# A change to a kernel

A Trainium2 kernel in Tile for eight cores. Each change is traced through the code before it is run; then its result is given, and at the end why.

## The inputs

From the reference program:

~~~python
D_MODEL = 1024
BATCH = 1
SEQ = 2048
DEPTH = 2
CTX_LEN = 256
GRID_W = 64
Q_BLOCK = 128
ROPE_THETA = 10000.0
EPS = 1e-6
MLA_HEADS = 6
MLA_Q_RANK = 256
MLA_KV_RANK = 128
MLA_NOPE = 64
MLA_ROPE = 32
MLA_V = 64
MLA_WIDTH = MLA_HEADS * MLA_V
GQA_HEADS = 6
GQA_KV_HEADS = 2
GQA_HEAD_DIM = 64
GQA_WIDTH = GQA_HEADS * GQA_HEAD_DIM
CONV_CH = 256
CONV_K = 31
MIX_WIDTH = MLA_WIDTH + GQA_WIDTH + CONV_CH
L_MLA_KV = 0
L_MLA_KR = L_MLA_KV + MLA_KV_RANK
L_GQA_K = L_MLA_KR + MLA_ROPE
L_GQA_V = L_GQA_K + GQA_KV_HEADS * GQA_HEAD_DIM
KV_COLS = L_GQA_V + GQA_KV_HEADS * GQA_HEAD_DIM
OFF_MLA_Q = 0
OFF_KV = OFF_MLA_Q + MLA_Q_RANK
OFF_GQA_Q = OFF_KV + KV_COLS
OFF_CONV = OFF_GQA_Q + GQA_WIDTH
OFF_GATE = OFF_CONV + 2 * CONV_CH
IN_COLS = OFF_GATE + MIX_WIDTH
kernel_name = "hybrid_mla_gqa_conformer_dit"
_drawn_inputs = setup_float32
def setup_float32(seed: int = 0) -> dict:
    key = jax.random.key(0)
    ks = jax.random.split(key, 24)
    f32 = jnp.float32
    nrm = lambda k, shape, s: jax.random.normal(k, shape, f32) * s
    L, D = DEPTH, D_MODEL
    return {
        'x': nrm(ks[0], (BATCH, SEQ, D), 1.0),
        'c': nrm(ks[1], (BATCH, D), 1.0),
        'ctx': nrm(ks[2], (BATCH, CTX_LEN, D), 1.0),
        'c_ctx': nrm(ks[3], (D,), 1.0),
        'norm_w': 1.0 + nrm(ks[4], (L, D), 0.05),
        'w_mod': nrm(ks[5], (L, D, 3 * D), 0.5 * D ** -0.5),
        'b_mod': nrm(ks[6], (L, 3 * D), 0.02),
        'w_in': nrm(ks[7], (L, D, IN_COLS), D ** -0.5),
        'mla_q_norm': 1.0 + nrm(ks[8], (L, MLA_Q_RANK), 0.05),
        'mla_w_uq': nrm(ks[9], (L, MLA_Q_RANK, MLA_HEADS * (MLA_NOPE + MLA_ROPE)), MLA_Q_RANK ** -0.5),
        'mla_kv_norm': 1.0 + nrm(ks[10], (L, MLA_KV_RANK), 0.05),
        'mla_w_ukv': nrm(ks[11], (L, MLA_KV_RANK, MLA_HEADS * (MLA_NOPE + MLA_V)), MLA_KV_RANK ** -0.5),
        'gqa_q_norm': 1.0 + nrm(ks[12], (L, GQA_HEAD_DIM), 0.05),
        'gqa_k_norm': 1.0 + nrm(ks[13], (L, GQA_HEAD_DIM), 0.05),
        'conv_dw_w': nrm(ks[14], (L, CONV_K, CONV_CH), CONV_K ** -0.5),
        'conv_dw_b': nrm(ks[15], (L, CONV_CH), 0.02),
        'conv_ln_w': 1.0 + nrm(ks[16], (L, CONV_CH), 0.05),
        'conv_ln_b': nrm(ks[17], (L, CONV_CH), 0.02),
        'conv_pw_w': nrm(ks[18], (L, CONV_CH, CONV_CH), CONV_CH ** -0.5),
        'conv_pw_b': nrm(ks[19], (L, CONV_CH), 0.02),
        'w_out': nrm(ks[20], (L, MIX_WIDTH, D), MIX_WIDTH ** -0.5),
        'final_norm_w': 1.0 + nrm(ks[21], (D,), 0.05),
    }
def setup_float32(seed=0):
    import zlib
    import numpy as np
    out = dict(_drawn_inputs(seed))
    spreads = {}
    factors = {'ctx': 8.0,
     'c_ctx': 7.48,
     'norm_w': 8.0,
     'b_mod': 6.087,
     'mla_q_norm': 8.0,
     'mla_w_uq': 4.122,
     'mla_kv_norm': 8.0,
     'gqa_q_norm': 8.0,
     'gqa_k_norm': 8.0,
     'conv_dw_b': 8.0,
     'conv_ln_w': 8.0,
     'conv_ln_b': 8.0,
     'conv_pw_b': 8.0}
    for name, (base, spread) in spreads.items():
        noise = np.random.default_rng([zlib.crc32(name.encode()), seed]).standard_normal(out[name].shape)
        drawn = base * np.exp(spread * noise) if base else spread * noise
        out[name] = __import__('jax').numpy.asarray(drawn.astype(out[name].dtype))
    for name, factor in factors.items():
        out[name] = (out[name] * factor).astype(out[name].dtype)
    return out
def setup_inputs():
    return {k: jnp.asarray(v).astype(jnp.bfloat16) for k, v in setup_float32(0).items()}
~~~

## The kernel

This version passes the check below. Parts that the changes do not touch are left out, as marked.

~~~python
import numpy as np
import concourse.bass as bass
from concourse import mybir
from concourse.masks import make_identity
F32, F16, BF16 = mybir.dt.float32, mybir.dt.float16, mybir.dt.bfloat16
AF, ALU, AX = mybir.ActivationFunctionType, mybir.AluOpType, mybir.AxisListType
ALL = ("core_a", "core_b", "hbm")
GROUPS = [list(range(8))]
EPS = 1e-6
KONE = 64.0
def input_shard_spec():
    return {
        "x": (None, ALL, None),
        "ctx": (None, ALL, None),
        "w_mod": (None, None, ALL),
    }
def _rope_tables():
    tab = np.zeros((8, 3, 128, 192), np.float32)
    def cs(dim, row, col):
        half = dim // 4
        fr = 10000.0 ** (-np.arange(half, dtype=np.float64) / half)
        ar, ac = row[:, None] * fr[None], col[:, None] * fr[None]
        c = np.concatenate([np.cos(ar), np.cos(ar), np.cos(ac), np.cos(ac)], 1)
        s = np.concatenate([-np.sin(ar), np.sin(ar), -np.sin(ac), np.sin(ac)], 1)
        return c, s
    for r in range(8):
        for t in range(2):
            pos = r * 256 + t * 128 + np.arange(128)
            c, s = cs(32, pos // 64, pos % 64)
            tab[r, t, :, 0:32], tab[r, t, :, 32:64] = c, s
            c, s = cs(64, pos // 64, pos % 64)
            tab[r, t, :, 64:128], tab[r, t, :, 128:192] = c, s
        tab[r, 2, :, 0:32] = 1.0
        tab[r, 2, :, 64:128] = 1.0
    return tab.reshape(24, 128, 192)
TILES = [(0, 128), (128, 128), (256, 32)]
def kernel(tc, ins, outs):
    nc = tc.nc
    out = outs[0]
    V, S, P, T, SY = nc.vector, nc.scalar, nc.gpsimd, nc.tensor, nc.sync
    pid = nc.partition_id()
    from contextlib import ExitStack
    es = ExitStack()
    with es:
        cst = es.enter_context(tc.sbuf_pool(name="cst", bufs=1))
        wp = es.enter_context(tc.sbuf_pool(name="wp", bufs=1))
        st = es.enter_context(tc.sbuf_pool(name="st", bufs=2))
        kp = es.enter_context(tc.sbuf_pool(name="kp", bufs=1))
        dr = es.enter_context(tc.tile_pool(name="dr", bufs=1, space=bass.MemoryType.DRAM))
        pp = es.enter_context(tc.psum_pool(name="pp", bufs=2))
        cnt = [0]
        def ps_mm(dtype=F32, free=512):
            cnt[0] += 1
            return pp.tile([128, free], dtype, name=f"mm{cnt[0]}", tag="mm", bufs=3)
        def ps_st():
            cnt[0] += 1
            return pp.tile([128, 512], F32, name=f"st{cnt[0]}", tag="st", bufs=3)
        def ps_o(dtype=F32, free=512):
            cnt[0] += 1
            return pp.tile([128, free], dtype, name=f"po{cnt[0]}", tag="po", bufs=2)
        SLOT = {}
        for nm in ("xhat", "xb0", "xb1", "xb2", "gb0", "gb1", "ob"):
            SLOT[nm] = ("big4", 4096, 3)
        for nm in ("kv", "sq", "qb", "sqq", "q32", "ropeA", "ropeB", "gq", "gk", "h32", "otmp", "cx", "c32", "z", "junk", "ccv"):
            SLOT[nm] = ("mid", 2560, 8)
        for nm in ("th", "zz", "scp"):
            SLOT[nm] = ("sm", 1280, 5)
        for nm in ("h0", "h1", "KS0", "KS1", "pt"):
            SLOT[nm] = ("A", 4608, 5)
        def stage():
            t = stile([128, 2048], F16, "stg")
            return [t[:, q * 768:(q + 1) * 768].rearrange("p (h d) -> p h d", h=6) for q in range(2)]
        SLOT["stg"] = SLOT["diag"] = ("big4", 4096, 3)
        SLOT["fw"] = ("big4", 4096, 3)
        def stile(shape, dtype, tag, bufs=None):
            cnt[0] += 1
            if tag in SLOT:
                slot, size, bufs = SLOT[tag]
                es_ = mybir.dt.size(dtype)
                free = int(np.prod(shape[1:]))
                t = st.tile([128, size // es_], dtype, name=f"{tag}{cnt[0]}", tag=slot, bufs=bufs)
                v = t[0:shape[0], 0:free]
                if len(shape) == 3:
                    v = v.rearrange("p (a b) -> p a b", b=shape[2])
                return v
            return st.tile(shape, dtype, name=f"{tag}{cnt[0]}", tag=tag, bufs=bufs)
        id32 = cst.tile([128, 128], F32, name="id32")
        id16 = cst.tile([128, 128], F16, name="id16")
        idb = cst.tile([128, 128], BF16, name="idb")
# ... lines 90 to 92 left out
        mhalf = cst.tile([128, 16], F32, name="mhalf")
        V.memset(mhalf[:], -0.5)
        vecc = cst.tile([16, 128], BF16, name="vecc")
        S.dma_start(out=vecc[0:8, :], in_=ins["c"][:, :].flatten().rearrange("(r p) -> r p", p=128))
        S.dma_start(out=vecc[8:16, :], in_=ins["c_ctx"][:].rearrange("(r p) -> r p", p=128))
        vec = cst.tile([86, 128], BF16, name="vec")
        row = {}
        at = 0
        for nm, n in (("norm_w", 16), ("b_mod", 48), ("mla_q_norm", 4),
                      ("mla_kv_norm", 2), ("conv_dw_b", 4), ("conv_ln_w", 4), ("conv_ln_b", 4), ("conv_pw_b", 4)):
            ap = ins[nm]
            flat = ap[:] if len(ap.shape) == 1 else ap[:, :].flatten()
            S.dma_start(out=vec[at:at + n, :], in_=flat.rearrange("(r p) -> r p", p=128))
            row[nm] = at
            at += n
        dww = cst.tile([124, 128], BF16, name="dww")
        S.dma_start(out=dww[:], in_=ins["conv_dw_w"][:, :, :].flatten().rearrange("(r p) -> r p", p=128))
        wmt = wp.tile([128, 8, 1024], BF16, name="wmt", tag="w_out", bufs=1)
        wm = [wmt[:].rearrange("p a b -> p (a b)")[:, l * 3072:(l + 1) * 3072].rearrange("p (k n) -> p k n", k=8) for l in range(2)]
        for l in range(2):
            SY.dma_start(out=wm[l], in_=ins["w_mod"][l, :, :].rearrange("(k p) n -> p k n", p=128))
        x = [cst.tile([n, 1024], F32, name=f"x{i}") for i, (o, n) in enumerate(TILES)]
        xb = [stile([n, 1024], BF16, f"xb{i}", bufs=1) for i, (o, n) in enumerate(TILES)]
        SY.dma_start(out=xb[0][:], in_=ins["x"][0, 0:128, :])
        SY.dma_start(out=xb[1][:], in_=ins["x"][0, 128:256, :])
        SY.dma_start(out=xb[2][:], in_=ins["ctx"][0, :, :])
        WG = ((256, 672), (1056, 1184, 1312, 1440), (1184, 1312, 1440, 1568), (0, 256), (672, 1056),
              (1568, 1952), (1952, 2336), (2336, 2592))
        def load_weights(l, gate=None, first=0):
            src = ins["w_in"][l, :, :].rearrange("(k p) n -> p k n", p=128)
            wmap = {}
            def load_in(gs):
                for gi in gs:
                    g = WG[gi]
                    w = wp.tile([128, 8, 416], BF16, name=f"w{l}_{gi}", tag="w_in", bufs=3)
                    at_ = 0
                    if gate is not None and gi >= first:
                        V.tensor_copy(w[:, 0, 0:1], gate)
                    for a, b in zip(g[::2], g[1::2]):
                        SY.dma_start(out=w[:, :, at_:at_ + b - a], in_=src[:, :, a:b])
                        wmap[a, b] = (w, at_ - a)
                        at_ += b - a
            def get(k, a, b):
                for (x0, x1), (w, sh) in wmap.items():
                    if x0 <= a and b <= x1:
                        return w[:, k, a + sh:b + sh]
                assert 0, (a, b)
            load_in((0,))
            uq = wp.tile([128, 2, 576], BF16, name=f"uq{l}", tag="uq", bufs=1)
            SY.dma_start(out=uq[:], in_=ins["mla_w_uq"][l, :, :].rearrange("(k p) n -> p k n", p=128))
            ukv = wp.tile([128, 768], BF16, name=f"ukv{l}", tag="ukv", bufs=1)
            SY.dma_start(out=ukv[:], in_=ins["mla_w_ukv"][l, :, :])
            load_in((1, 2, 3, 4, 5, 6, 7))
            pw = wp.tile([128, 2, 256], BF16, name=f"pw{l}", tag="pw", bufs=2)
            SY.dma_start(out=pw[:], in_=ins["conv_pw_w"][l, :, :].rearrange("(k p) n -> p k n", p=128))
            return get, uq, ukv, pw
        def load_wout(l):
            wo = wp.tile([128, 8, 1024], BF16, name=f"wo{l}", tag="w_out", bufs=1)
            SY.dma_start(out=wo[:], in_=ins["w_out"][l, :, :].rearrange("(k p) n -> p k n", p=128))
            return wo
        rope = cst.tile([128, 3, 192], F32, name="rope")
        rtab = nc.inline_tensor(_rope_tables(), name="rope_tab")
        P.dma_start(out=rope[:], in_=rtab[bass.ds(pid * 3, 3), :, :].rearrange("t p f -> p t f"))
        gqw = cst.tile([128, 2, 2, 64], BF16, name="gqw")
        for j, nm in enumerate(("gqa_q_norm", "gqa_k_norm")):
            P.dma_start(out=gqw[:, j, :, :], in_=ins[nm][:, :].partition_broadcast(128))
        for i, (o, n) in enumerate(TILES):
            V.tensor_copy(x[i][:], xb[i][:])
        VC_ = cst.tile([128, 16], F32, name="VCv")
# ... lines 162 to 164 left out
        VT = cst.tile([128, 86], F32, name="VT")
# ... lines 166 to 168 left out
        DWT = cst.tile([128, 2, 31, 2], F32, name="DWT")
# ... lines 170 to 173 left out
        th = cst.tile([128, 16], F32, name="cth")
        S.activation(th[:], cc, AF.Tanh, scale=0.5)
        sc = cst.tile([128, 16], F32, name="csc")
        V.scalar_tensor_tensor(sc[:], th[:], 1.0, cc, op0=ALU.add, op1=ALU.mult)
        V.tensor_scalar(sc[:], sc[:], 0.5, None, op0=ALU.mult)
        s4 = cst.tile([128, 8, 4], F16, name="s4")
# ... lines 180 to 182 left out
        modS = cst.tile([128, 3, 2, 2], F32, name="modS")
        modR = cst.tile([128, 8, 12], F32, name="modR")
# ... lines 185 to 194 left out
        def allgather(dst, src, pattern):
            with tc.collective(replica_groups=GROUPS, shared_outs=[dst], sems=1) as cc_:
                (recv,) = cc_.sems
                inc = cc_.remote_dma_broadcast_einops(dst, src, remote_sem=recv, repeat=pattern)
                cc_.wait_inc(recv, inc, acquire=[dst])
        modI = modS
        allgather(modR[:], modS[:].rearrange("p j l s -> p (j l s)"), "R p f -> S p R f")
        wts = load_weights(0, modR[:, 0, 0:1], 1)
        MB = cst.tile([128, 24, 2, 2], F32, name="MB")
        modv = modR[:].rearrange("p r (j l s) -> p (r j) l s", j=3, l=2)
        bm = VT[:, row["b_mod"]:row["b_mod"] + 48].rearrange("p (l k) -> p k l", l=2)
        for s in range(2):
            V.tensor_tensor(MB[:, :, :, s], modv[:, :, :, s], bm, op=ALU.add)
        G = cst.tile([128, 2, 2, 8], F32, name="G")
        for l in range(2):
            for s in range(2):
                V.scalar_tensor_tensor(G[:, l, s, :], MB[:, 8:16, l, s], 1.0,
                                       VT[:, row["norm_w"] + 8 * l: row["norm_w"] + 8 * l + 8],
                                       op0=ALU.add, op1=ALU.mult)
        def gate_bcast(l, s):
            gb = stile([128, 1024], F32, f"gb{s}", bufs=1)
            for hh in range(2):
                pg = ps_mm()
                for j in range(4):
                    gc = stile([128, 128], F32, "gcol")
                    V.tensor_copy(gc[:], MB[:, 16 + hh * 4 + j, l, s:s + 1].broadcast_to([128, 128]))
                    T.matmul(pg[:, j * 128:(j + 1) * 128], gc[:], id32[:], start=True, stop=True)
                S.copy(gb[:, hh * 512:(hh + 1) * 512], pg[:])
            return gb
        def rstd_of(ss, n, w, scale):
            ms = stile([128, 8], F32, "ms")
            rs = stile([128, 8], F32, "rs", bufs=6)
            P.tensor_scalar(ms[0:n, 0:w], ss, scale, EPS, op0=ALU.mult, op1=ALU.add)
            P.tensor_tensor(rs[0:n, 0:w], ms[0:n, 0:w], mhalf[0:n, 0:w], op=ALU.pow)
            return rs[0:n, 0:w]
        KB = [kp.tile([128, 8, 288], F16, name=f"kb{i}") for i in range(6)]
        for i, kb in enumerate(KB):
            V.memset(kb[96:128, :, :], KONE if i < 4 else 0.0)
        kbn = [0, 0]
        negX = [cst.tile([128, 97], F16, name=f"negX{i}") for i in range(4)]
        for z in negX:
            P.memset(z[:], 0.0)
        nx = [0]
        HR = cst.tile([128, 10, 120], F16, name="HR")
        P.memset(HR[:], 0.0)
        def layer(l, wts):
            w, uq, ukv, pw = wts
            last = l == 1
            hilo = l == 0
            parts = 2 if hilo else 1
            hh = [stile([128, 8, 288], F16, f"h{i}", bufs=1) for i in range(parts)]
            xhs = []
            for i, (o, n) in enumerate(TILES):
                junk = stile([128, 1024], BF16, "junk", bufs=1)
                ss = stile([128, 1], F32, "ss", bufs=3)
                S.activation(junk[0:n, :], x[i][:], AF.Square, accum_out=ss[0:n, :])
                rs = rstd_of(ss[0:n, :], n, 1, 1.0 / 1024)
                xh = stile([128, 1024], F32, "xhat")
                V.tensor_scalar(xh[0:n, :], x[i][:], rs, None, op0=ALU.mult)
                xhs.append(xh)
            for k in range(8):
                pt = ps_mm()
                for i, (o, n) in enumerate(TILES):
                    T.transpose(pt[:, o:o + n], xhs[i][0:n, k * 128:(k + 1) * 128], id32[0:n, 0:n])
                for s, o, n in ((0, 0, 256), (1, 256, 32)):
                    if hilo or k % 2 == 0:
                        S.activation(hh[0][:, k, o:o + n], pt[:, o:o + n], AF.Identity,
                                     bias=MB[:, k, l, s:s + 1], scale=G[:, l, s, k:k + 1])
                    else:
                        V.tensor_scalar(hh[0][:, k, o:o + n], pt[:, o:o + n], G[:, l, s, k:k + 1],
                                        MB[:, k, l, s:s + 1], op0=ALU.mult, op1=ALU.add)
                if hilo:
# ... lines 267 to 273 left out
            for tab, j, f in ((Cq, 0, 0.125), (Ck, 1, 1.0)):
                gw = gqw[:, j, l, :]
                for i in range(3):
                    V.scalar_tensor_tensor(tab[:, i, 0, :], rope[:, i, 64:128], f, gw, op0=ALU.mult, op1=ALU.mult)
                    sv = rope[:, i, 128:192].rearrange("p (a h f) -> p a h f", a=2, h=2)
                    gv = gw.rearrange("p (a h f) -> p a h f", a=2, h=2)
                    ov = tab[:, i, 1, :].rearrange("p (a h f) -> p a h f", a=2, h=2)
                    for q in range(2):
                        V.scalar_tensor_tensor(ov[:, :, q, :], sv[:, :, q, :], f, gv[:, :, 1 - q, :],
                                               op0=ALU.mult, op1=ALU.mult)
            def do_rope(src, n, nh, d, ct, stb, tag):
                A = stile([128, 6, 64], F32, "ropeA")
                B = stile([128, 6, 64], F32, "ropeB")
# ... lines 287 to 298 left out
            def inproj(ps, o, n, a, b, k_parts):
                for k in range(8):
                    for q in range(k_parts):
                        T.matmul(ps, hh[q][:, k, o:o + n], w(k, a, b), start=(k == 0 and q == 0),
                                 stop=(k == 7 and q == k_parts - 1))
            def normT(src, n, nk, rs, grow, gscale, res):
# ... lines 305 to 311 left out
                c32 = stile([128, 2, 128], F32, "c32")
                chi = stile([128, 2, 128], F16, "chi", bufs=3)
                clo = stile([128, 2, 128], F16, "clo", bufs=3) if hilo else None
                for j in range(nk):
                    gcol = VT[:, grow + j:grow + j + 1]
# ... lines 317 to 322 left out
            def split(dst, src, sl):
                S.copy(dst[0][sl], src)
                if hilo:
                    V.tensor_tensor(dst[1][sl], src, dst[0][sl], op=ALU.subtract)
            def heads_T(stg, dst, n, o, h0, nh, rows):
                for q in range(parts):
                    r = rows[q]
                    pt = ps_o(F16, 1024)
                    for h in range(nh):
                        T.transpose(pt[0:r, h * n:(h + 1) * n], stg[q][0:n, h, 0:r], id16[0:n, 0:n])
                    (S.copy if q == 0 else V.tensor_copy)(dst[q][0:r, h0:h0 + nh, o:o + n],
                                                          pt[0:r, 0:nh * n].rearrange("p (h n) -> p h n", h=nh))
            def interleave(gens):
                gens = list(gens)
                while gens:
                    for g in list(gens):
                        try:
                            next(g)
                        except StopIteration:
                            gens.remove(g)
            KS = [stile([96, 8, 288], F16, f"KS{i}", bufs=1) for i in range(parts)]
            VS = stile([128, 2, 8, 65], F16, "VS", bufs=1)
            VCt = stile([32, 8, 65], F16, "VCt", bufs=1)
            VCS = stile([16, 2, 8, 65], F16, "VCS", bufs=1)
            P.memset(VS[:, :, :, 64:65], 1.0)
            P.memset(VCt[:, :, 64:65], 1.0)
            def kv_chain(i):
                o, n = TILES[i]
                ps = ps_mm()
                inproj(ps[0:n, 0:416], o, n, 256, 672, parts)
                kv = stile([128, 416], F32, "kv")
                S.copy(kv[0:n, :], ps[0:n, 0:416])
                yield
                sq = stile([128, 416], F32, "sq")
                ss = stile([128, 8], F32, "kss", bufs=3)
                S.activation(sq[0:n, 0:128], kv[0:n, 0:128], AF.Square, accum_out=ss[0:n, 0:1])
                S.activation(sq[0:n, 160:288], kv[0:n, 160:288], AF.Square)
                V.tensor_reduce(ss[0:n, 1:3], sq[0:n, 160:288].rearrange("p (g d) -> p g d", g=2), axis=AX.X, op=ALU.add)
                V.tensor_scalar(ss[0:n, 1:3], ss[0:n, 1:3], 2.0, None, op0=ALU.mult)
                rs = rstd_of(ss[0:n, 0:3], n, 3, 1.0 / 128)
                yield
                ct = []
                yield from normT(kv[0:n, 0:128], n, 1, rs[:, 0:1], row["mla_kv_norm"] + l, 1.0, ct)
                pks = []
                for g in range(2):
                    pk = ps_mm()
                    for q in range(parts):
                        T.matmul(pk[0:n, 0:384], ct[q][:, 0, 0:n], ukv[:, g * 384:(g + 1) * 384], start=(q == 0), stop=(q == parts - 1))
                    pks.append(pk[0:n, 0:384].rearrange("p (h d) -> p h d", h=3))
                vdst = VS[:, i, :, :] if i < 2 else VCt[:]
                stg = stage()
                for g in range(2):
                    split(stg, pks[g][:, :, 0:64], (slice(0, n), slice(g * 3, g * 3 + 3), slice(0, 64)))
                    S.copy(vdst[:, g * 3:g * 3 + 3, 0:64], pks[g][:, :, 64:128])
                P.tensor_copy(vdst[:, 6:8, 0:64], kv[0:n, 288:416].rearrange("p (g d) -> p g d", g=2))
                kr = do_rope(kv[0:n, 128:160].unsqueeze(1), n, 1, 32, rope[0:n, i, 0:32], rope[0:n, i, 32:64], "kr")
                split(stg, kr.broadcast_to([n, 6, 32]), (slice(0, n), slice(0, 6), slice(64, 96)))
                yield
                heads_T(stg, KS, n, o, 0, 6, (96, 96))
                yield
                stg = stage()
                for q in range(parts):
                    P.memset(stg[q][0:n, 0:2, 64:96], 0.0)
                gk = stile([128, 2, 64], F32, "gk")
                V.tensor_tensor(gk[0:n], kv[0:n, 160:288].rearrange("p (g d) -> p g d", g=2),
                                rs[:, 1:3].unsqueeze(2).broadcast_to([n, 2, 64]), op=ALU.mult)
                gr = do_rope(gk[0:n], n, 2, 64, Ck[0:n, i, 0, :], Ck[0:n, i, 1, :], "gk")
                split(stg, gr, (slice(0, n), slice(0, 2), slice(0, 64)))
                yield
                heads_T(stg, KS, n, o, 6, 2, (96, 96))
            interleave(kv_chain(i) for i in range(3))
            SY.dma_start(out=VCS[:, 0, :, :], in_=VCt[0:16])
            SY.dma_start(out=VCS[:, 1, :, :], in_=VCt[16:32])
            KD = [dr.tile([96, 8, 8 * 288], F16, name=f"KD{l}_{q}") for q in range(parts)]
            VX = cst.tile([128, 8, 1040], F16, name=f"VX{l}", tag="VX")
            VC = cst.tile([128, 1040], F16, name=f"VC{l}", tag="VC")
            ntok = 256 if last else 288
            YC = stile([128, 2, 348], F16, "YC", bufs=1)
            if not last:
                P.memset(YC[:], 0.0)
            HB = stile([128, 2, 4, 15], F16, "HB", bufs=1)
            if last:
                P.memset(HB[:], 0.0)
            def chmajor(ps, a):
                for k in range(8):
                    T.matmul(ps, w(k, a, a + 128), hh[0][:, k, 0:ntok], start=(k == 0), stop=(k == 7))
            for c in range(2):
                pa, pg = ps_st(), ps_st()
                chmajor(pg[:, 0:ntok], 1312 + c * 128)
                chmajor(pa[:, 0:ntok], 1056 + c * 128)
                th = stile([128, 288], F32, "th")
                S.activation(th[:, 0:ntok], pg[:, 0:ntok], AF.Tanh, scale=0.5)
                V.scalar_tensor_tensor(YC[:, c, 15:271], th[:, 0:256], 1.0, pa[:, 0:256], op0=ALU.add, op1=ALU.mult)
                if not last:
                    V.scalar_tensor_tensor(YC[:, c, 301:333], th[:, 256:288], 1.0, pa[:, 256:288], op0=ALU.add, op1=ALU.mult)
            P.tensor_copy(HB[:, :, 0, :], YC[:, :, 15:30])
            P.tensor_copy(HB[:, :, 1, :], YC[:, :, 256:271])
            if not last:
                P.tensor_copy(HB[:, :, 2, :], YC[:, :, 301:316])
                P.tensor_copy(HB[:, :, 3, :], YC[:, :, 318:333])
            sends = [(KD[q][:, :, :], KS[q][:].rearrange("p h t -> p (h t)"), "R p f -> S p R f") for q in range(parts)]
            sends += [(VX[:], VS[:].rearrange("p a h d -> p (a h d)"), "R p f -> S p R f"),
                      (VC[:], VCS[:].rearrange("p a h d -> p (a h d)"), "R p f -> S (R p) f"),
                      (HR[:, 1:9, :], HB[:].rearrange("p c s t -> p (c s t)"), "R p f -> S p R f")]
            with tc.collective(replica_groups=GROUPS, shared_outs=[d for d, _, _ in sends], sems=len(sends)) as cc_:
                incs = [cc_.remote_dma_broadcast_einops(d, a, remote_sem=sm, repeat=pat)
                        for (d, a, pat), sm in zip(sends, cc_.sems)]
                for (d, a, pat), sm, inc in zip(sends, cc_.sems, incs):
                    cc_.wait_inc(sm, inc, acquire=[d])
            gT = stile([128, 8, 288], F16, "gT", bufs=1)
            def gates(j):
                pg = ps_st()
                chmajor(pg[:, 0:ntok], 1568 + j * 128)
                th = stile([128, 288], F32, "th")
                S.activation(th[:, 0:ntok], pg[:, 0:ntok], AF.Tanh, scale=0.5)
                V.scalar_tensor_tensor(gT[:, j, 0:ntok], th[:, 0:ntok], 1.0, pg[:, 0:ntok], op0=ALU.add, op1=ALU.mult)
            QS = [stile([128, 12, 288], F16, f"QS{i}", bufs=1) for i in range(parts)]
            def q_chain(i):
                o, n = TILES[i]
                qb = stile([128, 640], F32, "qb")
                for a, b, w0 in ((0, 256, 0), (256, 640, 416)):
                    ps = ps_mm()
                    inproj(ps[0:n, 0:b - a], o, n, a + w0, b + w0, parts)
                    S.copy(qb[0:n, a:b], ps[0:n, 0:b - a])
                yield
                sq = stile([128, 640], F32, "sqq", bufs=1)
                ss = stile([128, 8], F32, "kss", bufs=3)
                S.activation(sq[0:n, 0:256], qb[0:n, 0:256], AF.Square, accum_out=ss[0:n, 0:1])
                S.activation(sq[0:n, 256:640], qb[0:n, 256:640], AF.Square)
                V.tensor_reduce(ss[0:n, 1:7], sq[0:n, 256:640].rearrange("p (g d) -> p g d", g=6), axis=AX.X, op=ALU.add)
                V.tensor_scalar(ss[0:n, 1:7], ss[0:n, 1:7], 4.0, None, op0=ALU.mult)
                rs = rstd_of(ss[0:n, 0:7], n, 7, 1.0 / 256)
                yield
                ct = []
                yield from normT(qb[0:n, 0:256], n, 2, rs[:, 0:1], row["mla_q_norm"] + 2 * l, 96.0 ** -0.5, ct)
                q32 = stile([128, 6, 96], F32, "q32")
                for g in range(2):
                    pq = ps_mm()
                    for k in range(2):
                        for q in range(parts):
                            T.matmul(pq[0:n, 0:288], ct[q][:, k, 0:n], uq[:, k, g * 288:(g + 1) * 288],
                                     start=(k == 0 and q == 0), stop=(k == 1 and q == parts - 1))
                    S.copy(q32[0:n, g * 3:g * 3 + 3, :], pq[0:n, 0:288].rearrange("p (h d) -> p h d", h=3))
# ... lines 466 to 490 left out
            for c in range(2):
                V.tensor_copy(YC[:, c, 0:15], HR[:, bass.ds(pid, 1), c * 60 + 15:c * 60 + 30].rearrange("p a t -> p (a t)"))
                V.tensor_copy(YC[:, c, 271:286], HR[:, bass.ds(pid + 2, 1), c * 60:c * 60 + 15].rearrange("p a t -> p (a t)"))
                if not last:
                    V.tensor_copy(YC[:, c, 286:301], HR[:, bass.ds(pid, 1), c * 60 + 45:c * 60 + 60].rearrange("p a t -> p (a t)"))
                    V.tensor_copy(YC[:, c, 333:348], HR[:, bass.ds(pid + 2, 1), c * 60 + 30:c * 60 + 45].rearrange("p a t -> p (a t)"))
            wd = 256 if last else 318
            CVs = {}
# ... lines 499 to 501 left out
                def diags(u):
                    dg[u] = stile([128, 16, 128], BF16, "diag")
                    for t in range(u * 16, min(31, u * 16 + 16)):
                        V.tensor_scalar(dg[u][:, t % 16, :], idb[:], DWT[:, l, t, c:c + 1], None, op0=ALU.mult)
# ... lines 506 to 516 left out
            yT = gT
            cT = stile([128, 2, 288], F16, "cT", bufs=1)
            def conv_ln(i):
                    o, n = TILES[i]
                    co = o if i < 2 else 286
                    pt = ps_mm()
                    for c in range(2):
                        T.transpose(pt[0:n, c * 128:(c + 1) * 128], CVs[c][:, co:co + n], id32[:])
                    stt = stile([128, 6], F32, "bns")
                    mv = stile([128, 2], F32, "bna")
                    V.bn_stats(stt[0:n], pt[0:n, 0:256])
                    V.bn_aggr(mv[0:n], stt[0:n])
                    rs = rstd_of(mv[0:n, 1:2], n, 1, 1.0)
                    z = stile([128, 256], F32, "z")
                    V.tensor_scalar(z[0:n], pt[0:n, 0:256], mv[0:n, 0:1], rs, op0=ALU.subtract, op1=ALU.mult)
                    yield
                    pt2 = ps_mm()
                    for c in range(2):
                        T.transpose(pt2[:, c * 128:c * 128 + n], z[0:n, c * 128:(c + 1) * 128], id32[0:n, 0:n])
                    for c in range(2):
                        zz = stile([128, 128], F32, "zz")
                        lw, lb = row["conv_ln_w"] + 2 * l + c, row["conv_ln_b"] + 2 * l + c
                        V.tensor_scalar(zz[:, 0:n], pt2[:, c * 128:c * 128 + n], VT[:, lw:lw + 1], VT[:, lb:lb + 1],
                                        op0=ALU.mult, op1=ALU.add)
                        th = stile([128, 288], F32, "th")
                        S.activation(th[:, 0:n], zz[:, 0:n], AF.Tanh, scale=0.5)
                        V.scalar_tensor_tensor(cT[:, c, o:o + n], th[:, 0:n], 1.0, zz[:, 0:n], op0=ALU.add, op1=ALU.mult)
            def conv_pw():
                hb = stile([128, 2], F32, "hb")
                V.tensor_scalar(hb[:], VT[:, row["conv_pw_b"] + 2 * l:row["conv_pw_b"] + 2 * l + 2], 0.5, None, op0=ALU.mult)
                for m in range(2):
                    pc = ps_mm()
                    for c in range(2):
                        T.matmul(pc[:, 0:ntok], pw[:, c, m * 128:(m + 1) * 128], cT[:, c, 0:ntok], start=(c == 0), stop=(c == 1))
                    tmp = stile([128, 288], F32, "th")
                    S.activation(tmp[:, 0:ntok], pc[:, 0:ntok], AF.Identity, bias=hb[:, m:m + 1], scale=0.25)
                    V.tensor_tensor(yT[:, 6 + m, 0:ntok], tmp[:, 0:ntok], gT[:, 6 + m, 0:ntok], op=ALU.mult)
            KT, KC = {}, {}
            def load_one(kh, q):
                cnt[0] += 1
                kt = KB[kbn[0] % 4 if q == 0 else 4 + kbn[1] % 2]
                kbn[q] += 1
                cols = slice(kh * 288, (kh + 1) * 288)
                if hilo and kh >= 6 and q == 1:
                    SY.dma_start(out=kt[0:64, :, :], in_=KD[0][0:64, :, cols])
                    SY.dma_start(out=kt[64:128, :, :], in_=KD[1][0:64, :, cols])
                else:
                    SY.dma_start(out=kt[0:96, :, :], in_=KD[q][:, :, cols])
                kc = kp.tile([128, 2, 8, 16], F16, name=f"kc{cnt[0]}", tag=f"kc{q}", bufs=4 - 2 * q)
                P.tensor_copy(kc[:], kt[:, :, 256:288].rearrange("p r (a t) -> p a r t", a=2))
                KC[kh, q] = kc
                KT.setdefault(kh, {})[q] = kt
            def load_hi(kh):
                if kh not in KT:
                    load_one(kh, 0)
            def load_lo(kh):
                if hilo and 1 not in KT[kh]:
                    load_one(kh, 1)
            O = {}
            def new_o(j):
                O[j] = [stile([n, 2, 64], F16, f"O{i}") for i, (o, n) in enumerate(TILES)]
            def finish_pair(j):
                for i, (o, n) in enumerate(TILES[0:2] if last else TILES):
                    pt = ps_mm(F16, 1024)
                    T.transpose(pt[:, 0:n], O[j][i][:].rearrange("p h d -> p (h d)"), id16[0:n, 0:n])
                    V.tensor_tensor(yT[:, j, o:o + n], pt[:, 0:n], gT[:, j, o:o + n], op=ALU.mult)
            def kvh(h):
                return h if h < 6 else 6 + (h - 6) // 3
            def neg_dve(mx, n):
                z = negX[nx[0] % 4]
                nx[0] += 1
                m1 = stile([128, 1], F32, "m1", bufs=4)
                V.tensor_reduce(m1[0:n], mx, axis=AX.X, op=ALU.max, negate=True)
                V.tensor_scalar(z[0:n, 96:97], m1[0:n], 1.0 / KONE, None, op0=ALU.mult)
                return z
            def neg_pe(h, z, n, o):
                pr = ps_mm()
                T.matmul(pr[0:97, 0:n], z[0:n, :], id16[0:n, 0:n], start=True, stop=True)
                V.tensor_copy(QS[1 if hilo and h >= 6 else 0][96:97, h, o:o + n], pr[96:97, 0:n])
            MX, NZ = {}, {}
            def s_part(h, j):
                kt = KT[kvh(h)][0]
                kr_ = 96 if hilo and h >= 6 else 128
                if j == 10:
                    ps = ps_mm()
                    T.matmul(ps[0:32, 0:256], QS[0][0:kr_, h, 256:288], kt[0:kr_, :, 256:288], start=True, stop=True)
                    NZ[h, 2] = neg_dve(ps[0:32, 0:256], 32)
                    return
# ... lines 605 to 611 left out
                if p < 4:
                    T.matmul(ps[:, :], q, kt[0:kr_, 2 * p:2 * p + 2, 0:256], start=True, stop=True)
                else:
                    T.matmul(ps[:, 0:256], q, kt[0:kr_, :, 256:288], start=True, stop=True)
                if (last and p in (1, 3)) or (h >= 6 and p == 1):
                    sc = stile([128, 512], BF16, "scp")
# ... lines 618 to 622 left out
                if p == 4:
                    NZ[h, t] = neg_dve(mx[:], 128)
            def kchunk(kh, a_, rows, c):
                kt = KT[kh][a_]
                if c < 16:
                    return kt[0:rows, c // 2, (c % 2) * 128:(c % 2) * 128 + 128]
                a = c - 16
                return KC[kh, a_][0:rows, a, :, :].rearrange("p r t -> p (r t)")
            def vchunk(c, kh):
                if c < 16:
                    b = (c % 2) * 520 + kh * 65
                    return VX[:, c // 2, b:b + 65]
                b = (c - 16) * 520 + kh * 65
                return VC[:, b:b + 65]
            def st_mm(ps, kt, c, h, o, n):
                prods = [(0, 0)]
                if hilo:
                    prods = [(0, 1), (1, 0), (0, 0)] if h < 6 else [(1, 0), (0, 1)]
                for i, (a, b) in enumerate(prods):
                    T.matmul(ps, kchunk(kvh(h), a, 128, c), QS[b][:, h, o:o + n], start=(i == 0), stop=(i == len(prods) - 1))
            queue = []
            def pump(keep):
                while len(queue) > keep:
                    queue.pop(0)()
            def pv_group(h, g, pts, po):
                for c in (2 * g, 2 * g + 1):
                    for t in range(2):
                        T.matmul(po[:, t * 65:(t + 1) * 65], pts[c // 8][:, c % 8, t * 128:(t + 1) * 128],
                                 vchunk(c, kvh(h)), start=(c == 0 and t == 0), stop=(c == 17 and t == 1),
                                 skip_group_check=True)
            def pv_end(h, po, ptc):
                if ptc is not None:
                    for a in range(2):
                        T.matmul(po[0:32, 130:195], ptc[:, a * 32:(a + 1) * 32], vchunk(16 + a, kvh(h)),
                                 start=(a == 0), stop=(a == 1), skip_group_check=True)
                rz = stile([128, 4], F32, "rz")
                V.reciprocal(rz[:, 0:2], po[:, 0:130].rearrange("p (t d) -> p t d", t=2)[:, :, 64])
                for t in range(2):
                    V.tensor_scalar(O[h // 2][t][:, h % 2, :], po[:, t * 65:t * 65 + 64], rz[:, t:t + 1], 0.5, op0=ALU.mult, op1=ALU.mult)
                if ptc is not None:
                    V.reciprocal(rz[0:32, 2:3], po[0:32, 194:195])
                    V.tensor_scalar(O[h // 2][2][:, h % 2, :], po[0:32, 130:194], rz[0:32, 2:3], 0.5, op0=ALU.mult, op1=ALU.mult)
            def slot(idx, order, extra):
                h = order[idx]
                if idx + 1 < len(order):
                    for t in range(2 if last else 3):
                        o, n = TILES[t]
                        neg_pe(order[idx + 1], NZ[order[idx + 1], t], n, o)
                if idx + 3 < len(order):
                    load_hi(kvh(order[idx + 3]))
                if h % 2 == 0:
                    new_o(h // 2)
                sp = list(range(10 if last else 11)) if idx + 2 < len(order) else []
                pts, po, ptc = [], ps_o(), None
                kt = KT[kvh(h)]
                for g in range(9):
                    ps = ps_st()
                    for c in range(2):
                        st_mm(ps[:, c * 256:(c + 1) * 256], kt, 2 * g + c, h, 0, 256)
                    if g % 4 == 0:
                        pt = stile([128, 8, 256], BF16, "pt")
# ... lines 684 to 686 left out
                    queue.append(lambda g=g: pv_group(h, g, pts, po))
                    for _ in range(2 if len(sp) > 9 - g else 1):
                        if sp:
                            s_part(order[idx + 2], sp.pop(0))
                    if g == 4 and not last:
                        ps = ps_mm()
                        for a in range(2):
                            st_mm(ps[:, a * 32:(a + 1) * 32], kt, 16 + a, h, 256, 32)
                        ptc = stile([128, 64], BF16, "ptc")
                        S.activation(ptc[:], ps[:, 0:64], AF.Exp)
                    pump(3)
                    if extra:
                        extra.pop(0)()
                if idx + 2 < len(order):
                    load_lo(kvh(order[idx + 2]))
                queue.append(lambda: pv_end(h, po, ptc))
# ... lines 703 to 705 left out
            order = list(range(12))
            with tc.manual_schedule(engines={mybir.EngineType.PE}):
                for a in range(3):
                    load_hi(kvh(order[a]))
# ... lines 710 to 725 left out
                    elif idx == 4:
                        gens = [conv_ln(i) for i in range(2 if last else 3)]
                        for _ in range(2):
                            for ge in gens:
                                extra.append(lambda ge=ge: next(ge, None))
                    elif idx == 5:
                        extra = [lambda: None, conv_pw]
                    slot(idx, order, extra)
                pump(0)
            for i, (o, n) in enumerate(TILES[0:2] if last else TILES):
                if i != 1:
                    gb = gate_bcast(l, 0 if i < 2 else 1)
                for a in (0, 512):
                    ps = ps_mm()
                    for k in range(8):
                        T.matmul(ps[0:n, :], yT[:, k, o:o + n], wo[:, k, a:a + 512], start=(k == 0), stop=(k == 7))
                    tmp = stile([128, 512], F32, "otmp")
                    V.tensor_tensor(tmp[0:n], ps[0:n, :], gb[0:n, a:a + 512], op=ALU.mult)
                    P.tensor_tensor(x[i][:, a:a + 512], x[i][:, a:a + 512], tmp[0:n], op=ALU.add)
            return nwts
        nw = layer(0, wts)
        layer(1, nw)
        fw = stile([128, 1024], BF16, "fw")
        P.dma_start(out=fw[:], in_=ins["final_norm_w"][:].partition_broadcast(128))
        ob = stile([128, 2, 1024], BF16, "ob")
        fin = [cst.tile([128, 8, 1024], BF16, name="fin0", tag="VX"),
               wp.tile([128, 8, 1024], BF16, name="fin1", tag="w_out", bufs=1)]
        for i in range(2):
            junk = stile([128, 1024], F32, "xhat")
            ss = stile([128, 1], F32, "ss", bufs=3)
            S.activation(junk[:], x[i][:], AF.Square, accum_out=ss[:])
            rs = rstd_of(ss[:], 128, 1, 1.0 / 1024)
            V.scalar_tensor_tensor(ob[:, i, :], x[i][:], rs, fw[:], op0=ALU.mult, op1=ALU.mult)
        with tc.collective(replica_groups=GROUPS, shared_outs=[f[:] for f in fin], sems=2) as cc_:
            incs = [cc_.remote_dma_broadcast_einops(fin[i][:], ob[:, i, :], remote_sem=cc_.sems[i], repeat="R p f -> S p R f")
                    for i in range(2)]
            for i in range(2):
                cc_.wait_inc(cc_.sems[i], incs[i], acquire=[fin[i][:]])
        ov = out[0, :, :].rearrange("(r i p) f -> i p r f", r=8, i=2)
        for i in range(2):
            for g in range(2):
                SY.dma_start(out=ov[i, :, g * 4:g * 4 + 4, :], in_=fin[i][:, g * 4:g * 4 + 4, :])
~~~

## The check

Each version is built for the chip and then run in the instruction-level simulator with its race detector on. The run must end, and the outputs must be finite and agree with the reference within bounds. A version can fail by a data race, a semaphore race, a deadlock, NaN or inf, wrong values, a read of memory that it has not written, or a refusal by the build. The simulator fills memory that was never written with NaN and refuses most reads of bytes that still belong to an earlier tile. Tile gives a tile its slot at its first write; tiles of one tag take their slots in the order in which the code first writes them, while other ready work may be reordered; a deadlock over slots is found when the kernel is built.

## Change 1, to the kernel above

~~~diff
--- before.py
+++ after.py
@@ -2,6 +2,7 @@
 import concourse.bass as bass
 from concourse import mybir
 from concourse.masks import make_identity
+from concourse.replica_groups import get_cc_xor_peer_info
 F32, F16, BF16 = mybir.dt.float32, mybir.dt.float16, mybir.dt.bfloat16
 AF, ALU, AX = mybir.ActivationFunctionType, mybir.AluOpType, mybir.AxisListType
 ALL = ("core_a", "core_b", "hbm")
@@ -228,8 +229,11 @@
             P.tensor_tensor(rs[0:n, 0:w], ms[0:n, 0:w], mhalf[0:n, 0:w], op=ALU.pow)
             return rs[0:n, 0:w]
         KB = [kp.tile([128, 8, 288], F16, name=f"kb{i}") for i in range(6)]
-        for i, kb in enumerate(KB):
-            V.memset(kb[96:128, :, :], KONE if i < 4 else 0.0)
+        KCB = [kp.tile([128, 2, 8, 16], F16, name=f"kcb{i}") for i in range(6)]
+        def init_kb():
+            for i in range(6):
+                V.memset(KB[i][96:128, :, :], KONE if i < 4 else 0.0)
+                V.memset(KCB[i][96:128, :, :, :], KONE if i < 4 else 0.0)
         kbn = [0, 0]
         negX = [cst.tile([128, 97], F16, name=f"negX{i}") for i in range(4)]
         for z in negX:
@@ -391,6 +395,8 @@
                 yield
                 heads_T(stg, KS, n, o, 6, 2, (96, 96))
             interleave(kv_chain(i) for i in range(3))
+            if l == 0:
+                init_kb()
             SY.dma_start(out=VCS[:, 0, :, :], in_=VCt[0:16])
             SY.dma_start(out=VCS[:, 1, :, :], in_=VCt[16:32])
             KD = [dr.tile([96, 8, 8 * 288], F16, name=f"KD{l}_{q}") for q in range(parts)]
@@ -424,11 +430,12 @@
             sends += [(VX[:], VS[:].rearrange("p a h d -> p (a h d)"), "R p f -> S p R f"),
                       (VC[:], VCS[:].rearrange("p a h d -> p (a h d)"), "R p f -> S (R p) f"),
                       (HR[:, 1:9, :], HB[:].rearrange("p c s t -> p (c s t)"), "R p f -> S p R f")]
-            with tc.collective(replica_groups=GROUPS, shared_outs=[d for d, _, _ in sends], sems=len(sends)) as cc_:
-                incs = [cc_.remote_dma_broadcast_einops(d, a, remote_sem=sm, repeat=pat)
-                        for (d, a, pat), sm in zip(sends, cc_.sems)]
-                for (d, a, pat), sm, inc in zip(sends, cc_.sems, incs):
-                    cc_.wait_inc(sm, inc, acquire=[d])
+            for part in (sends[0:1], sends[1:]):
+                with tc.collective(replica_groups=GROUPS, shared_outs=[d for d, _, _ in part], sems=len(part)) as cc_:
+                    incs = [cc_.remote_dma_broadcast_einops(d, a, remote_sem=sm, repeat=pat)
+                            for (d, a, pat), sm in zip(part, cc_.sems)]
+                    for (d, a, pat), sm, inc in zip(part, cc_.sems, incs):
+                        cc_.wait_inc(sm, inc, acquire=[d])
             gT = stile([128, 8, 288], F16, "gT", bufs=1)
             def gates(j):
                 pg = ps_st()
@@ -554,16 +561,19 @@
             KT, KC = {}, {}
             def load_one(kh, q):
                 cnt[0] += 1
-                kt = KB[kbn[0] % 4 if q == 0 else 4 + kbn[1] % 2]
+                bi = kbn[0] % 4 if q == 0 else 4 + kbn[1] % 2
+                kt, kc = KB[bi], KCB[bi]
                 kbn[q] += 1
                 cols = slice(kh * 288, (kh + 1) * 288)
+                pieces = [(0, 96, KD[q])]
                 if hilo and kh >= 6 and q == 1:
-                    SY.dma_start(out=kt[0:64, :, :], in_=KD[0][0:64, :, cols])
-                    SY.dma_start(out=kt[64:128, :, :], in_=KD[1][0:64, :, cols])
-                else:
-                    SY.dma_start(out=kt[0:96, :, :], in_=KD[q][:, :, cols])
-                kc = kp.tile([128, 2, 8, 16], F16, name=f"kc{cnt[0]}", tag=f"kc{q}", bufs=4 - 2 * q)
-                P.tensor_copy(kc[:], kt[:, :, 256:288].rearrange("p r (a t) -> p a r t", a=2))
+                    pieces = [(0, 64, KD[0]), (64, 128, KD[1])]
+                for a, b, kd in pieces:
+                    SY.dma_start(out=kt[a:b, :, :], in_=kd[0:b - a, :, cols])
+                for a, b, kd in pieces:
+                    for u in range(2):
+                        SY.dma_start(out=kc[a:b, u, :, :],
+                                     in_=kd[0:b - a, :, kh * 288 + 256 + u * 16:kh * 288 + 272 + u * 16])
                 KC[kh, q] = kc
                 KT.setdefault(kh, {})[q] = kt
             def load_hi(kh):
@@ -757,11 +767,21 @@
             rs = rstd_of(ss[:], 128, 1, 1.0 / 1024)
             V.scalar_tensor_tensor(ob[:, i, :], x[i][:], rs, fw[:], op0=ALU.mult, op1=ALU.mult)
         with tc.collective(replica_groups=GROUPS, shared_outs=[f[:] for f in fin], sems=2) as cc_:
-            incs = [cc_.remote_dma_broadcast_einops(fin[i][:], ob[:, i, :], remote_sem=cc_.sems[i], repeat="R p f -> S p R f")
-                    for i in range(2)]
-            for i in range(2):
-                cc_.wait_inc(cc_.sems[i], incs[i], acquire=[fin[i][:]])
+            for arm in tc.SwitchCoreId([mybir.EngineType.Pool], n=128):
+                r = arm.logical % 8
+                if r:
+                    peer = get_cc_xor_peer_info(arm.logical, r)
+                    for i in range(2):
+                        cc_.remote_dma(fin[i][:, r, :], ob[:, i, :], remote_sem=cc_.sems[i], pid=peer.peer_pid,
+                                       routing_id=peer.peer_routing_id,
+                                       dma_engine_mask=peer.peer_dma_mask)
+                else:
+                    cc_.wait_entry_barrier(synchronizes=[f[:] for f in fin])
+                    inc = sum(bin(get_cc_xor_peer_info(arm.logical + q, q).peer_dma_mask).count("1") for q in range(1, 8))
+                    for i in range(2):
+                        cc_.wait_inc(cc_.sems[i], inc, acquire=[fin[i][:]])
         ov = out[0, :, :].rearrange("(r i p) f -> i p r f", r=8, i=2)
         for i in range(2):
-            for g in range(2):
-                SY.dma_start(out=ov[i, :, g * 4:g * 4 + 4, :], in_=fin[i][:, g * 4:g * 4 + 4, :])
+            S.dma_start(out=ov[i, :, 0, :], in_=ob[:, i, :])
+            for a, b in ((1, 4), (4, 8)):
+                SY.dma_start(out=ov[i, :, a:b, :], in_=fin[i][:, a:b, :])
~~~

### Trace

1. The diff, hunk by hunk.
- Import: `get_cc_xor_peer_info` is added.
- KB setup: `KCB`, six [128,2,8,16] F16 tiles in `kp`, is added. The memsets of `KB` rows 96:128 move into `init_kb()`, which also fills `KCB` rows 96:128.
- Layer: `init_kb()` is called after the kv chains when `l == 0`.
- Sends: one collective becomes two, `sends[0:1]` and `sends[1:]`.
- `load_one`: `kc` becomes `KCB[bi]`, filled by SY DMAs from `KD` in place of a Pool copy from `kt`.
- End: the broadcast of `ob` becomes `remote_dma` inside `tc.SwitchCoreId`, with waits in one arm. Output row 0 comes from `ob`, rows 1 to 7 from `fin`.

2. Space. Each `KCB` tile is 2*8*16*2 = 512 bytes per partition, so six take 3072. The removed `kc` tags held 4 (`kc0`) and 2 (`kc1`) buffers of 512, also 3072. The total does not move.

3. Who writes rows 96:128 of `KCB` before a read? `init_kb` writes all six, KONE for 0 to 3 and 0.0 for 4 and 5, the values the old copy took from the matching `KB`. The call precedes `load_one` in program order. The start at partition 96 with 32 rows is the form the `KB` memset already has. Layer 1 does not repeat it; do the constants survive layer 0? Buffers 0 to 3 are loaded only by `(0, 96, KD[q])`, so rows 96:128 stay.

4. Low-part buffers. In layer 0, kh = 0..5 with q = 1 take bi = 4,5,4,5,4,5 and rely on zeros in rows 96:128. kh = 6 takes 4 and kh = 7 takes 5, with pieces (0,64,KD[0]) and (64,128,KD[1]), so all 128 rows are replaced. Layer 1 has `hilo` false and `load_lo` loads nothing. No later read needs the zeros again. Closed.

5. Shapes and order inside `kc`. For kh = 0, u = 0 the source columns are 256:272, and for u = 1 272:288. For kh = 7, u = 1 they are 2288:2304, the last columns of a 288 block, with 8*288 = 2304 in the row total. Source [96,8,16] goes to `kc[0:96, u, :, :]`, also [96,8,16]. The old view was `p r (a t) -> p a r t`, so element (u, r, t) is the same token. For pieces of 64 rows, `kd[0:64]` feeds 0:64 and then 64:128, as the old `kt` loads did.

6. Reuse of a `KCB` slot. At slot idx, `load_hi(kvh(order[idx + 3]))` for kh = 4 (idx 1) overwrites bi = 0, last used by kh = 0. The `KC` reads of kh = 0 are the `st_mm` calls with c = 16, 17, issued directly in slot 0, not through `queue`. They precede the overwrite in PE order, so the write can wait on them without a cycle, and Tile tracks this access. The low side: `load_lo` of kh = 2 follows slot 0's matmuls and takes bi = 4, last read by kh = 0 in slot 0. kh = 6 in `KT` is loaded once for three heads. Closed by `if kh not in KT` and `if hilo and 1 not in KT[kh]`.

7. Does a DMA reading `KD` outrun the gather? `KD[q]` is in `shared_outs` of one of the two collectives, and `wait_inc(sm, inc, acquire=[d])` is traced for each before the loads. The new reads name the same `KD` tiles, so they depend on that acquire as the `kt` loads do.

8. The split collective. Layer 0: part one is `KD[0]` with one semaphore, part two is `KD[1]`, `VX`, `VC`, `HR` with four. Layer 1: one and three. Could the first wait stop a peer from sending? Every core issues its `KS[0]` broadcast before its own wait, and the first collective needs nothing from the second. The `HB` copies are written earlier in the code. Each `part` zips with its own `cc_.sems`, so no increment can meet the wait of the other part. No cycle is seen.

9. The last collective, by arms. For arm.logical = 0, r = 0: the else branch runs, with `wait_entry_barrier` and two `wait_inc`. For arm 1, r = 1: `get_cc_xor_peer_info(1, 1)`, whose name gives the peer 1 xor 1 = 0. Arm 4: 4 xor 4 = 0. Arm 7: 7 xor 7 = 0. So seven cores each write `fin[i][:, r, :]` on core 0 and nowhere else. Core 0 receives rows 1 to 7 and takes its row 0 from its own `ob`.

10. Does the count on core 0 match? `inc` sums the mask bits of q = 1..7, with the masks of `get_cc_xor_peer_info(0 + q, q)`, the same call each sender makes. Each of the two semaphores gets one DMA from each sender. If an engine in the mask posts one, the sum is the total. The Trainium skill's page on DMA says that a semaphore counts participating engines that finish independently, which agrees. The entry barrier for the senders lies in the builder and is not printed; core 0 waits for it explicitly because it issues no send. No fault is established here.

11. Who writes `fin` on cores 1 to 7? Question: can another statement fill rows 1 to 7 there? Old code: `remote_dma_broadcast_einops(fin[i][:], ...)` with "R p f -> S p R f" wrote all eight rows on every core. New code: only `remote_dma` writes `fin`, and its only target is the core with r = 0. On core 1 no local instruction and no peer writes `fin[0]` or `fin[1]`, and no `wait_inc(... acquire=[fin[i][:]])` runs in its arm.

12. Who reads it? After the collective, outside any arm:
`for a, b in ((1, 4), (4, 8)): SY.dma_start(out=ov[i, :, a:b, :], in_=fin[i][:, a:b, :])`.
SY runs this on all eight cores; the switch names only `mybir.EngineType.Pool`. On core 1, trip i = 0 with (1,4) reads `fin0` rows 1 to 3, bytes 2048 to 8191 of the partition.

13. What lies in those bytes? `fin0` has tag "VX" in `cst`, the single buffer that held layer 1's `VX`: 8*1040*2 = 16640 bytes, over the 16384 of `fin0`. Its last writers are layer 1's remote writes of `VX`. `fin1` has tag "w_out", and its bytes last held the output weights (`load_wout` is printed, its call site is left out). So on cores 1 to 7 the read meets bytes still belonging to an earlier tile, which the check refuses.

14. Could it be harmless because only core 0's `out` matters? That would excuse the values: on core 1, row 0 of `out` also gets core 1's own `ob`. It does not excuse the read, which core 1 executes. The remaining doubt is whether the tracing of an acquire in arm 0 hands the slot over on every core; the printed lines give no write there.

15. Forecast. The `KCB` loads and the split sends hold up. The fault is the unguarded output DMA from `fin` on seven cores that nothing fills, a read of another tile's bytes. It does not depend on the schedule. Wrong values on those cores would be next, if their outputs are compared. A pass remains possible if ownership is passed to `fin` by the collective itself and only core 0 is compared.

Verdict before the run: it reads memory that it has not written, or goes out of bounds (chance of passing: 38 in 100).

### Result

The version read memory that it had not written, or went out of bounds.

~~~text
concourse.bass_interp.WorkerFailure: Worker process crashed during simulation: 2 (exit code 1), 3 (exit code 1), 4 (exit code 1), 5 (exit code 1), 6 (exit code 1), 7 (exit code 1), 8 (exit code 1)
Worker 2 raised RuntimeError: Attempt to read data for sbuf tensor fin0_6565 (id: 808) accessed memory that's potentially conflicting with
- VX1_4233 (line 403, id: 512)
(The other workers' errors are in this exception's `raised`, and on stderr.)
~~~

## Why change 1 failed

Another version passed the same check. Against the failing version:

~~~diff
--- before.py
+++ after.py
@@ -767,21 +767,20 @@
             rs = rstd_of(ss[:], 128, 1, 1.0 / 1024)
             V.scalar_tensor_tensor(ob[:, i, :], x[i][:], rs, fw[:], op0=ALU.mult, op1=ALU.mult)
         with tc.collective(replica_groups=GROUPS, shared_outs=[f[:] for f in fin], sems=2) as cc_:
-            for arm in tc.SwitchCoreId([mybir.EngineType.Pool], n=128):
+            ov = out[0, :, :].rearrange("(r i p) f -> i p r f", r=8, i=2)
+            for arm in tc.SwitchCoreId([mybir.EngineType.Pool, mybir.EngineType.SP], n=128):
                 r = arm.logical % 8
                 if r:
                     peer = get_cc_xor_peer_info(arm.logical, r)
                     for i in range(2):
                         cc_.remote_dma(fin[i][:, r, :], ob[:, i, :], remote_sem=cc_.sems[i], pid=peer.peer_pid,
-                                       routing_id=peer.peer_routing_id,
-                                       dma_engine_mask=peer.peer_dma_mask)
+                                       routing_id=peer.peer_routing_id, dma_engine_mask=peer.peer_dma_mask)
                 else:
                     cc_.wait_entry_barrier(synchronizes=[f[:] for f in fin])
                     inc = sum(bin(get_cc_xor_peer_info(arm.logical + q, q).peer_dma_mask).count("1") for q in range(1, 8))
                     for i in range(2):
+                        SY.dma_start(out=ov[i, :, 0, :], in_=ob[:, i, :])
+                    for i in range(2):
                         cc_.wait_inc(cc_.sems[i], inc, acquire=[fin[i][:]])
-        ov = out[0, :, :].rearrange("(r i p) f -> i p r f", r=8, i=2)
-        for i in range(2):
-            S.dma_start(out=ov[i, :, 0, :], in_=ob[:, i, :])
-            for a, b in ((1, 4), (4, 8)):
-                SY.dma_start(out=ov[i, :, a:b, :], in_=fin[i][:, a:b, :])
+                        for a, b in ((1, 4), (4, 8)):
+                            SY.dma_start(out=ov[i, :, a:b, :], in_=fin[i][:, a:b, :])
~~~

The final collective became a gather. In an arm with `r` nonzero a core only sends: `cc_.remote_dma(fin[i][:, r, :], ob[:, i, :], ...)`. By the xor pairing its target is the core with `r == 0`, the one arm that holds `wait_inc(..., acquire=[fin[i][:]])`. Yet `SY.dma_start(out=ov[i, :, a:b, :], in_=fin[i][:, a:b, :])` stands after the switch and runs on all eight cores.

Here `wait_inc` executes nothing; it makes this core's later accesses of the `acquire` buffers wait for a count. A read after the join waits for the largest count over the arms, but the join pads the other arms up to it. So on the seven senders the read is let through with nothing landed. `fin0` has `tag="VX"`, the single slot last held by `VX1`, the conflict named. Workers 2 to 8 fail; worker 1 is likely the receiver. The rule of the join is the tools' own; the message shows only its effect, the refused read of `fin0`.

The repair adds `mybir.EngineType.SP` to the switch and moves the `fin` reads, with the row 0 store, into the `else` arm. That is a cure: no core reads an unfilled `fin`. On a chip (not run) seven cores would copy stale bytes to `out`; whether that spoils the result depends on whether `out` is private per core, which is not printed.

The trace in hindsight. The forecast was right, by the right cause. Steps 11 to 13 decided it: no writer of `fin` on the senders, a read on every core, and `VX` bytes underneath. The recount holds: 8*1040*2 = 16640, 8*1024*2 = 16384, rows 1 to 3 at bytes 2048 to 8191. 

The result settles step 14's doubt: an acquire in arm 0 does not make the slot's bytes count as written by `fin0` on the other cores. Step 10's condition that each engine in the mask posts one rests on unprinted builder code; the passing version keeps the same sum. Step 13 leaned on the left-out `load_wout` call only for `fin1`, which the printed message does not name.

To carry over. When a broadcast becomes a gather inside per-core arms, check that every later read of the gathered buffer runs only on the core that receives it, since a wait declared in one arm protects no other core after the join.
